# A change to a kernel

A Trainium2 kernel in Tile for eight cores. Each change is traced through the code before it is run; then its result is given, and at the end why.

## The reference

~~~python
import jax, jax.numpy as jnp
from jax import lax
import numpy as np
D_MODEL = 1024
BATCH = 1
SEQ = 256
DEPTH = 1
POOL_WIDTH = D_MODEL // 2
POOL_WINDOWS = (2, 4, 8, 16)
N_POOL_GROUPS = len(POOL_WINDOWS)
POOL_GROUP = POOL_WIDTH // N_POOL_GROUPS
N_HEADS = 8
HEAD_DIM = 64
ATTN_WIDTH = N_HEADS * HEAD_DIM
MOBA_BLOCK = 256
MOBA_TOPK = 3
Q_CHUNK = 32
D_FF = 4 * D_MODEL
N_BRANCHES = 2
IN_WIDTH = POOL_WIDTH + 3 * ATTN_WIDTH + N_BRANCHES * D_MODEL
EPS = 1e-6
NEG = -1e30
kernel_name = "hybrid_pool_moba_gated_block"
def rmsnorm(x, g):
    xf = x.astype(jnp.float32)
    y = xf * lax.rsqrt(jnp.mean(xf * xf, axis=-1, keepdims=True) + EPS) * g.astype(jnp.float32)
    return y.astype(x.dtype)
def alibi_slopes(n_heads):
    return jnp.asarray(2.0 ** (-8.0 * np.arange(1, n_heads + 1) / n_heads), dtype=jnp.float32)
def pool_mixer(p, pool_w, pool_scale):
    pf = p.astype(jnp.float32)
    B, S, _ = pf.shape
    cs = jnp.concatenate([jnp.zeros_like(pf[:, :1]), jnp.cumsum(pf, axis=1)], axis=1)
    t = jnp.arange(S)
    outs = []
    for g, w in enumerate(POOL_WINDOWS):
        sl = slice(g * POOL_GROUP, (g + 1) * POOL_GROUP)
        lo = jnp.maximum(t + 1 - w, 0)
        win_sum = cs[:, 1:, sl] - cs[:, lo, sl]
        count = jnp.minimum(t + 1, w).astype(jnp.float32)[None, :, None]
        outs.append(win_sum / count - pf[:, :, sl])
    y = jnp.stack(outs, axis=2)
    y = jnp.einsum('bsgc,gcd->bsgd', y, pool_w.astype(jnp.float32))
    y = y.reshape(B, S, POOL_WIDTH) * pool_scale.astype(jnp.float32)
    return y.astype(p.dtype)
def moba_attention(q, k, v):
    B, S, H, Dh = q.shape
    nb = -(-S // MOBA_BLOCK)
    s_pad = nb * MOBA_BLOCK
    qf = q.transpose(0, 2, 1, 3).astype(jnp.float32) * (HEAD_DIM ** -0.5)
    pad = ((0, 0), (0, 0), (0, s_pad - S), (0, 0))
    kf = jnp.pad(k.transpose(0, 2, 1, 3).astype(jnp.float32), pad)
    vf = jnp.pad(v.transpose(0, 2, 1, 3).astype(jnp.float32), pad)
    kb = kf.reshape(B, H, nb, MOBA_BLOCK, Dh)
    vb = vf.reshape(B, H, nb, MOBA_BLOCK, Dh)
    slope = alibi_slopes(H)[None, :, None, None]
    t = jnp.arange(S)
    qblk = t // MOBA_BLOCK
    k_sel = min(MOBA_TOPK, nb - 1)
    if k_sel > 0:
        kmean = jnp.mean(kb, axis=3)
        gate = jnp.einsum('bhsd,bhnd->bhsn', qf, kmean)
        past = jnp.arange(nb)[None, :] < qblk[:, None]
        gate = jnp.where(past[None, None], gate, NEG)
        _, sel = lax.top_k(gate, k_sel)
    else:
        sel = jnp.zeros((B, H, S, 0), dtype=jnp.int32)
    n_chunks = S // Q_CHUNK
    q_c = qf.reshape(B, H, n_chunks, Q_CHUNK, Dh).transpose(2, 0, 1, 3, 4)
    sel_c = sel.reshape(B, H, n_chunks, Q_CHUNK, k_sel).transpose(2, 0, 1, 3, 4)
    bi = jnp.arange(B)[:, None, None]
    hi = jnp.arange(H)[None, :, None]
    kpos_in = jnp.arange(MOBA_BLOCK)
    def chunk_attn(args):
        c, qc, selc = args
        tq = c * Q_CHUNK + jnp.arange(Q_CHUNK)
        own = (c * Q_CHUNK) // MOBA_BLOCK
        k_own = lax.dynamic_slice_in_dim(kf, own * MOBA_BLOCK, MOBA_BLOCK, axis=2)
        v_own = lax.dynamic_slice_in_dim(vf, own * MOBA_BLOCK, MOBA_BLOCK, axis=2)
        ks = own * MOBA_BLOCK + kpos_in
        dist = (tq[:, None] - ks[None, :]).astype(jnp.float32)
        s_own = jnp.einsum('bhqd,bhkd->bhqk', qc, k_own) - slope * dist[None, None]
        s_own = jnp.where((ks[None, :] <= tq[:, None])[None, None], s_own, NEG)
        scores = [s_own]
        idxs = []
        for j in range(k_sel):
            idx = selc[..., j]
            kg = kb[bi, hi, idx]
            kpos = idx[..., None] * MOBA_BLOCK + kpos_in
            d = (tq[None, None, :, None] - kpos).astype(jnp.float32)
            s = jnp.einsum('bhqd,bhqkd->bhqk', qc, kg) - slope * d
            s = jnp.where((idx < own)[..., None], s, NEG)
            scores.append(s)
            idxs.append(idx)
        p = jax.nn.softmax(jnp.concatenate(scores, axis=-1), axis=-1)
        out = jnp.einsum('bhqk,bhkd->bhqd', p[..., :MOBA_BLOCK], v_own)
        for j, idx in enumerate(idxs):
            vg = vb[bi, hi, idx]
            pj = p[..., (j + 1) * MOBA_BLOCK:(j + 2) * MOBA_BLOCK]
            out = out + jnp.einsum('bhqk,bhqkd->bhqd', pj, vg)
        return out
    out = lax.map(chunk_attn, (jnp.arange(n_chunks), q_c, sel_c))
    out = out.transpose(1, 0, 3, 2, 4).reshape(B, S, H * Dh)
    return out.astype(q.dtype)
def setup_float32(seed: int = 0) -> dict:
    key = jax.random.key(0)
    ks = jax.random.split(key, 16)
    f32 = jnp.float32
    def nrm(k, shape, fan_in):
        return jax.random.normal(k, shape, f32) * (fan_in ** -0.5)
    def gain(k, shape):
        return 1.0 + 0.02 * jax.random.normal(k, shape, f32)
    L = DEPTH
    return {
        "x": jax.random.normal(ks[0], (BATCH, SEQ, D_MODEL), f32),
        "norm_mix_pre": gain(ks[1], (L, D_MODEL)),
        "w_in": nrm(ks[2], (L, D_MODEL, IN_WIDTH), D_MODEL),
        "b_gate": 0.01 * jax.random.normal(ks[3], (L, N_BRANCHES * D_MODEL), f32),
        "pool_w": nrm(ks[4], (L, N_POOL_GROUPS, POOL_GROUP, POOL_GROUP), POOL_GROUP),
        "pool_scale": gain(ks[5], (L, POOL_WIDTH)),
        "w_branch_pool": nrm(ks[6], (L, POOL_WIDTH, D_MODEL), POOL_WIDTH),
        "w_branch_attn": nrm(ks[7], (L, ATTN_WIDTH, D_MODEL), ATTN_WIDTH),
        "w_out": nrm(ks[8], (L, D_MODEL, D_MODEL), D_MODEL),
        "norm_mix_post": gain(ks[9], (L, D_MODEL)),
        "norm_mlp_pre": gain(ks[10], (L, D_MODEL)),
        "w_up": nrm(ks[11], (L, D_MODEL, D_FF), D_MODEL),
        "w_down": nrm(ks[12], (L, D_FF, D_MODEL), D_FF),
        "norm_mlp_post": gain(ks[13], (L, D_MODEL)),
    }
def reference_float32(x, norm_mix_pre, w_in, b_gate, pool_w, pool_scale, w_branch_pool, w_branch_attn, w_out,
              norm_mix_post, norm_mlp_pre, w_up, w_down, norm_mlp_post):
    B, S, _ = x.shape
    h = x
    o_q = POOL_WIDTH
    o_k = o_q + ATTN_WIDTH
    o_v = o_k + ATTN_WIDTH
    o_g = o_v + ATTN_WIDTH
    for l in range(DEPTH):
        u = rmsnorm(h, norm_mix_pre[l])
        z = u @ w_in[l]
        p = z[..., :o_q]
        q = z[..., o_q:o_k].reshape(B, S, N_HEADS, HEAD_DIM)
        k = z[..., o_k:o_v].reshape(B, S, N_HEADS, HEAD_DIM)
        v = z[..., o_v:o_g].reshape(B, S, N_HEADS, HEAD_DIM)
        g = z[..., o_g:] + b_gate[l]
        g_pool, g_attn = g[..., :D_MODEL], g[..., D_MODEL:]
        y_pool = pool_mixer(p, pool_w[l], pool_scale[l]) @ w_branch_pool[l]
        y_attn = moba_attention(q, k, v) @ w_branch_attn[l]
        m = jax.nn.sigmoid(g_pool) * y_pool + jax.nn.sigmoid(g_attn) * y_attn
        h = h + rmsnorm(m @ w_out[l], norm_mix_post[l])
        u2 = rmsnorm(h, norm_mlp_pre[l])
        a = jnp.square(jax.nn.relu(u2 @ w_up[l]))
        h = h + rmsnorm(a @ w_down[l], norm_mlp_post[l])
    return h
_drawn_inputs = setup_float32
def setup_float32(seed=0):
    import zlib
    import numpy as np
    out = dict(_drawn_inputs(seed))
    spreads = {}
    factors = {'norm_mix_pre': 3.095,
     'b_gate': 23.742,
     'pool_scale': 10.784,
     'norm_mix_post': 10.387,
     'norm_mlp_pre': 44.023,
     'norm_mlp_post': 54.194}
    for name, (base, spread) in spreads.items():
        noise = np.random.default_rng([zlib.crc32(name.encode()), seed]).standard_normal(out[name].shape)
        drawn = base * np.exp(spread * noise) if base else spread * noise
        out[name] = __import__('jax').numpy.asarray(drawn.astype(out[name].dtype))
    for name, factor in factors.items():
        out[name] = (out[name] * factor).astype(out[name].dtype)
    return out
def setup_inputs():
    return {k: jnp.asarray(v).astype(jnp.bfloat16) for k, v in setup_float32(0).items()}
def reference(**inputs):
    out = reference_float32(**{k: v.astype(jnp.float32) for k, v in inputs.items()})
    return jax.tree.map(lambda v: v.astype(jnp.bfloat16), out)
~~~

## The kernel

This version passes the check below. Lines that stand in the diff are not repeated here, as marked.

~~~python
import numpy as np
import ml_dtypes
import concourse.bass as bass
from concourse import mybir
BF = mybir.dt.bfloat16
F32 = mybir.dt.float32
OP = mybir.AluOpType
AF = mybir.ActivationFunctionType
AX = mybir.AxisListType
ET = mybir.EngineType
GROUPS = [list(range(8))]
EPS = 1e-6
def input_shard_spec():
# ... lines 14 to 19 stand in the diff
def _tables():
    bf = ml_dtypes.bfloat16
    t = np.arange(256)
    p = np.arange(128)
    band = np.zeros((8, 128, 272), dtype=np.float32)
    aug = np.zeros((8, 2, 2, 256), dtype=np.float32)
    cf = np.zeros((8, 128, 18), dtype=np.float32)
    for c in range(8):
        w = 2 ** (c // 2 + 1)
        cnt = np.minimum(t + 1, w).astype(np.float32)
        s = t[:, None]
        full = ((s <= t[None, :]) & (s > t[None, :] - w)).astype(np.float32)
        full -= np.diag(cnt)
        full /= w
        band[c, :, 0:144] = full[0:128, 0:144]
        band[c, :, 144:272] = full[128:256, 128:256]
        slope = 2.0 ** -(c + 1)
        aug[c, 0, 0] = slope
        aug[c, 0, 1] = t
        aug[c, 1, 0] = -slope * t
        aug[c, 1, 1] = 1.0
        cf[c, :, 0:16] = 1.0
        cf[c, 0:64, 0:16] = (w / cnt)[None, 0:16]
        cf[c, :, 16] = 0.125 if c == 1 else 1.0
    tab = np.concatenate([band.astype(bf), cf.view(bf)], axis=2)
    return tab, aug.astype(bf)
def kernel(tc, ins, outs):
    nc = tc.nc
    tab_np, aug_np = _tables()
    tab_d = nc.inline_tensor(tab_np, name="ctab_band")
    aug_d = nc.inline_tensor(aug_np, name="ctab_aug")
    def after(dma, other):
        tc.add_manual_dep(
            dma.ins, other.ins.name,
            mybir.DependencyInfo(mybir.DependencyClass.Sync, mybir.DependencyReason.DATA), reason="load order")
    with tc.sbuf_pool(name="sb", bufs=1) as P, tc.psum_pool(name="ps", bufs=1) as PS, tc.manual_schedule(
        engines={ET.PE, ET.Activation, ET.DVE, ET.SP}
    ):
        cnt = [0]
        def bank(tag, shape, dt=F32):
            cnt[0] += 1
            return PS.tile(shape, dt, tag=tag, bufs=1, name=f"{tag}_{cnt[0]}")
        def sb(name, shape, dt=F32):
# ... lines 63 to 73 stand in the diff
        win = {}
        for k0, kn in ((0, 2), (2, 2), (4, 2), (6, 2)):
            wt = sb(f"win{k0}", [128, kn, 512], BF)
            nc.sync.dma_start(out=wt[:], in_=win_v[:, k0 : k0 + kn, :])
            for i in range(kn):
                win[k0 + i] = wt[:, i, :]
        ident = sb("ident", [128, 128], BF)
        mask = sb("mask", [128, 128], BF)
        nc.gpsimd.memset(ident[:], 0.0)
        nc.gpsimd.affine_select(out=ident[:], in_=ident[:], compare_op=OP.not_equal, fill=1.0, base=0,
                                pattern=[[-1, 128]], channel_multiplier=1)
        nc.gpsimd.memset(mask[:], 0.0)
        nc.gpsimd.affine_select(out=mask[:], in_=mask[:], compare_op=OP.is_ge, fill=-1e30, base=0,
                                pattern=[[-1, 128]], channel_multiplier=1)
        fw = sb("fw", [128, 256], BF)
        nc.vector.memset(fw[:], 0.0)
        epst = sb("epst", [128, 1])
        nc.vector.memset(epst[:], EPS)
        onesb = sb("onesb", [128, 128], BF)
        nc.vector.memset(onesb[:], 1.0)
        dmy = sb("dmy", [128, 1])
        fbox = [bank("fill", [128, 512])]
        def fill(n, cols=256):
            fbank = fbox[0]
            for _ in range(n):
                nc.tensor.matmul(fbank[:, 0:cols], fw[:, 0:128], fw[:, 0:cols], start=True, stop=True, skip_group_check=True)
        def trans(out, in_, n):
# ... lines 101 to 107 stand in the diff
        a32v = a32[:].rearrange("p j t -> p (j t)")
        m32p = bank("w2", [128, 128])
        nc.tensor.matmul(m32p[:], a32v, a32v, start=True, stop=True)
        m32 = sb("m32", [128, 128])
        nc.vector.tensor_copy(m32[:], m32p[:])
        fill(2)
# ... lines 114 to 146 stand in the diff
        tab = sb("tab", [128, 308], BF)
        nc.sync.dma_start(out=tab[:], in_=tab_d[pidr, :, :].rearrange("o p f -> (o p) f"))
        band = tab[:, 0:272]
        cf = tab[:, 272:308].bitcast(F32)
        poolw = sb("poolw", [128, 4, 128], BF)
        nc.sync.dma_start(out=poolw[:], in_=ins["pool_w"][0].rearrange("g (c b) d -> (g c) b d", b=4))
        aug = sb("aug", [2, 2, 256], BF)
        nc.sync.dma_start(out=aug[:], in_=aug_d[pidr, :, :, :].rearrange("o p a f -> (o p) a f"))
        wbp = sb("wbp", [128, 4, 2, 64], BF)
        for r in range(2):
# ... lines 157 to 172 stand in the diff
            lhsT = win[k].rearrange("p (q b) -> p b q", b=4)[:, b, :]
# ... lines 174 to 179 stand in the diff
            if k == 2:
                for h in range(2):
# ... lines 182 to 200 stand in the diff
            n = 0
            ze = {}
            for b in range(4):
                zmm(b, 5)
                zmm(b, 6)
                zmm(b, 7)
                ze[b] = nc.vector.tensor_tensor(out=zT[:, b, :], in0=zps[b][:], in1=rstd[:], op=OP.mult)
                n += bc(zr[b::4], zT[:, b, :], remote_sem=sem[0], rearrange="R (S a) t -> S a R t")
            cc.wait_inc(sem[0], n, acquire=[zr[:]])
            wba = sb("wba", [128, 8, 2, 64], BF)
            for r in range(2):
                d = nc.sync.dma_start(
                    out=wba[0:64, :, r, :],
# ... lines 214 to 222 stand in the diff
            pwp = bank("mm0", [128, 4, 128], BF)
            for b in range(4):
                trans(pwp[:, b, :], poolw[:, b, :], 128)
            pwT = sb("pwT", [128, 512], BF)
            nc.vector.tensor_tensor(
                out=pwT[:].rearrange("p (g c b) -> p b g c", g=4, b=4), in0=pwp[:].rearrange("p b (g c) -> p b g c", g=4),
# ... lines 229 to 236 stand in the diff
                w = 128 * (i + 1)
                qs = slice(128 * i, 128 * i + 128)
                nc.tensor.matmul(S[i][:, 0:w], aug[:, 0, qs], aug[:, 1, 0:w], start=True, stop=False, skip_group_check=True)
                nc.tensor.matmul(S[i][:, qs], ident[:], mask[:], start=False, stop=False, skip_group_check=True)
            w2ps = []
            def pw_cols(e):
                return pwT[:, 64 * e : 64 * e + 64]
            def w2mm(q):
                w2p = bank(f"mm{1 + q}", [128, 4, 128])
                for e in range(4):
                    ee = 4 * q + e
                    for i in range(2):
                        nc.tensor.matmul(
                            w2p[64 * i : 64 * i + 64, e, :], pw_cols(ee),
                            wbp[:, ee // 2, :, :].rearrange("p r d -> p (r d)"), start=True, stop=True,
                            tile_position=(0, 64 * i), skip_group_check=True)
                w2ps.append(w2p)
            fbox[0] = bank("fill", [128, 512])
            fill(3)
            for i in range(2):
                w = 128 * (i + 1)
                qs = slice(128 * i, 128 * i + 128)
                nc.tensor.matmul(S[i][:, 0:w], zr[:, 1, qs], zr[:, 2, 0:w], start=False, stop=True, skip_group_check=True)
            vt = bank("mm3", [128, 4, 64], BF)
            for h in range(2):
                trans(vt[:, h, :], zr[:, 3, 128 * h : 128 * h + 128], 64)
            for h in range(2):
                trans(vt[:, 2 + h, :], zr[:, 0, 128 * h : 128 * h + 128], 64)
            w2mm(0)
            w2mm(1)
            vp = sb("vp", [128, 4, 64], BF)
            nm = [sb(f"nm{i}", [128, 1]) for i in range(2)]
            rs = [sb(f"rs{i}", [128, 1]) for i in range(2)]
            ex = [sb(f"ex{i}", [128, 256], BF) for i in range(2)]
            pr = [sb(f"pr{i}", [128, 256], BF) for i in range(2)]
            th = sb("th", [128, 2, 256])
            def gate(w):
                for r in range(2):
                    e = 2 * w + r
                    nc.scalar.activation(th[64 * r : 64 * r + 64, w, :], zr[:, 4 + e, :], AF.Tanh, scale=0.5, bias=bgT[:, e : e + 1])
            for i in range(2):
                w = 128 * (i + 1)
                nc.vector.tensor_reduce(nm[i][:], S[i][:, 0:w], AX.X, OP.max, negate=True)
                exe = nc.scalar.activation(ex[i][:, 0:w], S[i][:, 0:w], AF.Exp, bias=nm[i][:], accum_out=rs[i][:])
            nc.vector.tensor_copy(vp[:], vt[:])
            pps = bank("mm0", [128, 128])
            hi = dict(tile_position=(0, 64), skip_group_check=True)
            nc.tensor.matmul(pps[64:128, :], vp[:, 3, :], band[:, 144:272], start=True, stop=False, **hi)
            nc.tensor.matmul(pps[64:128, 0:16], vp[:, 2, :], band[:, 128:144], start=False, stop=True, **hi)
            nc.tensor.matmul(pps[0:64, :], vp[:, 2, :], band[:, 0:128], start=True, stop=True, skip_group_check=True)
            plT = sb("plT", [128, 128], BF)
            for i in range(2):
                w = 128 * (i + 1)
                nc.vector.reciprocal(rs[i][:], rs[i][:])
                nc.vector.tensor_scalar(pr[i][:, 0:w], ex[i][:, 0:w], rs[i][:], 0.5, OP.mult, OP.mult)
            pt0 = bank("w2", [128, 128], BF)
            trans(pt0[:], pr[0][:, 0:128], 128)
            fill(2)
            pT0 = sb("pT0", [128, 128], BF)
            nc.scalar.copy(pT0[:], pt0[:])
            nc.vector.tensor_tensor(out=plT[:, 0:16], in0=pps[:, 0:16], in1=cf[:, 0:16], op=OP.mult)
            pe = nc.scalar.copy(plT[:, 16:128], pps[:, 16:128])
            n = bc(pbuf[:], plT[:], remote_sem=sem[1], repeat="R p t -> S p R t")
            cc.wait_inc(sem[1], n, acquire=[pbuf[:]])
            pt1 = bank("mm3", [128, 256], BF)
            for h in range(2):
                trans(pt1[:, 128 * h : 128 * h + 128], pr[1][:, 128 * h : 128 * h + 128], 128)
            fill(2)
            ops = [bank(("w1", "w0")[i], [128, 128]) for i in range(2)]
            oT = sb("oT", [128, 128], BF)
            nc.tensor.matmul(ops[0][0:64, :], vp[:, 0, :], pT0[:], start=True, stop=True)
            oe0 = nc.scalar.copy(oT[0:64, :], ops[0][0:64, :])
            nc.scalar.copy(w2b[:, 0:4, :], w2ps[0][:])
            pT1 = sb("pT1", [128, 256], BF)
            pte = nc.vector.tensor_copy(pT1[:], pt1[:])
# ... lines 312 to 329 stand in the diff
                    for i in range(2):
                        hs = slice(64 * i, 64 * i + 64)
                        nc.tensor.matmul(
                            ps[i][:], w(hs, e), src[hs, e, :], start=(e == 0), stop=(e == 7),
                            tile_position=(64 * i, 0), skip_group_check=True)
                return ps
            yp = branch(("mm0", "mm2"), lambda hs, e: w2b[hs, e, :], pbuf)
            for i in range(2):
# ... lines 338 to 408 stand in the diff
            nc.vector.tensor_scalar(es[:], r1[:], r1[:], EPS, OP.mult, OP.mult)
# ... lines 410 to 444 stand in the diff
                            downmm(j, m)
                else:
                    for j in range(4):
                        for m in range(4):
                            downmm(j, m)
                dT = sb(f"dT{h}", [128, 4, 256], BF)
# ... lines 451 to 466 stand in the diff
                    nc.tensor.matmul(fin[h][:], rv[h][:, r, :, :].rearrange("p j t -> p (j t)"), ident[:], start=(r == 0), stop=(r == 7))
                nc.scalar.activation(junk[:, fs], fin[h][:], AF.Square, scale=c2[:], accum_out=s3[:, h : h + 1])
                nc.vector.scalar_tensor_tensor(dg[:, fs], fin[h][:], c2[:], gmlp[:, fs], OP.mult, OP.mult)
            for h in range(2):
                nc.tensor.matmul(n3[:], m32[:], s3[:, h : h + 1], start=(h == 0), stop=(h == 1))
            r3 = sb("r3", [128, 1])
            nc.scalar.activation(r3[:], n3[:], AF.Sqrt, scale=1.0 / 1024, bias=epst[:])
            nc.vector.reciprocal(r3[:], r3[:])
            fo = sb("fo", [128, 256], BF)
# ... lines 476 to 483 stand in the diff
            eng.dma_start(out=out_v[j], in_=fb[j][:])
~~~

## The check

Each version is built for the chip and then run in the instruction-level simulator with its race detector on. The run must end, and the outputs must be finite and agree with the reference within bounds. A version can fail by a data race, a semaphore race, a deadlock, NaN or inf, wrong values, a read of memory that it has not written, or a refusal by the build. The simulator fills memory that was never written with NaN and refuses most reads of bytes that still belong to an earlier tile. Tile gives a tile its slot at its first write; tiles of one tag take their slots in the order in which the code first writes them, while other ready work may be reordered; a deadlock over slots is found when the kernel is built.

## Change 1, to the kernel above

~~~diff
--- before.py
+++ after.py
@@ -14,6 +14,7 @@
     allc = ("core_a", "core_b", "hbm")
     return {
         "w_in": (None, None, allc),
+        "w_out": (None, None, allc),
         "w_up": (None, None, allc),
         "w_down": (None, allc, None),
     }
@@ -63,11 +64,12 @@
             return P.tile(shape, dt, name=name)
         x = ins["x"][0]
         xt = [sb(f"xt{h}", [128, 1024], BF) for h in range(2)]
-        vec = sb("vec", [8, 128], BF)
-        vec23 = sb("vec23", [12, 128], BF)
+        vec = sb("vec", [16, 128], BF)
+        vec23 = sb("vec23", [6, 128], BF)
         gmix = sb("gmix", [128, 256], BF)
         gmlp = sb("gmlp", [128, 256], BF)
-        nc.scalar.dma_start(out=vec[:], in_=ins["norm_mix_pre"][0].rearrange("(k p) -> k p", p=128))
+        nc.scalar.dma_start(out=vec[0:8, :], in_=ins["norm_mix_pre"][0].rearrange("(k p) -> k p", p=128))
+        nc.scalar.dma_start(out=vec[8:16, :], in_=ins["norm_mlp_pre"][0].rearrange("(k p) -> k p", p=128))
         for h in range(2):
             nc.sync.dma_start(out=xt[h][:], in_=x[128 * h : 128 * h + 128, :])
         win_v = ins["w_in"][0].rearrange("(k p) n -> p k n", p=128)
@@ -101,7 +103,6 @@
             nc.tensor.transpose(out, in_, ident[0:n, 0:n])
         nc.scalar.activation(dmy[:], epst[:], AF.Sqrt)
         nc.gpsimd.dma_start(out=vec23[0:4, :], in_=ins["pool_scale"][0].rearrange("(k p) -> k p", p=128))
-        nc.gpsimd.dma_start(out=vec23[4:12, :], in_=ins["norm_mlp_pre"][0].rearrange("(k p) -> k p", p=128))
         fill(7)
         a32 = sb("a32", [32, 4, 32], BF)
         nc.vector.tensor_copy(a32[:], ident[0:32, 0:32].unsqueeze(1).to_broadcast([32, 4, 32]))
@@ -114,33 +115,29 @@
         xg = sb("xg", [128, 8, 256], BF)
         xsq = sb("xsq", [128, 1024], BF)
         sx = sb("sx", [128, 2])
-        g1ps = bank("mm0", [128, 8], BF)
-        g1T = sb("g1T", [128, 8])
-        trans(g1ps[:], vec[:], 8)
+        g1ps = bank("mm0", [128, 16], BF)
+        g1T = sb("g1T", [128, 16])
+        g2T = g1T[:, 8:16]
+        trans(g1ps[:], vec[:], 16)
         nc.vector.tensor_copy(g1T[:], g1ps[:])
         srt = sb("srt", [128, 2])
-        late = []
+        xtp = []
         for h in range(2):
             ts = slice(128 * h, 128 * h + 128)
-            tl = [
-                (0, 2, bank(("mm1", "mm2")[h], [128, 2, 128], BF)),
-                (2, 3, bank(f"w{h}", [128, 3, 128], BF)),
-                (5, 3, bank(("w2", "fill")[h], [128, 3, 128], BF)),
-            ]
+            tp = bank(f"w{h}", [128, 8, 128], BF)
+            xtp.append(tp)
             nc.scalar.activation(xsq[:], xt[h][:], AF.Square, accum_out=sx[:, h : h + 1])
-            for k0, kn, tp in tl:
+            for k0, kn in ((0, 2), (2, 3), (5, 3)):
                 for k in range(kn):
-                    trans(tp[:, k, :], xt[h][:, 128 * (k0 + k) : 128 * (k0 + k) + 128], 128)
+                    trans(tp[:, k0 + k, :], xt[h][:, 128 * (k0 + k) : 128 * (k0 + k) + 128], 128)
                 if k0 < 5:
                     nc.vector.tensor_tensor(
-                        out=xg[:, k0 : k0 + kn, ts], in0=tp[:],
+                        out=xg[:, k0 : k0 + kn, ts], in0=tp[:, k0 : k0 + kn, :],
                         in1=g1T[:, k0 : k0 + kn].unsqueeze(2).to_broadcast([128, kn, 128]), op=OP.mult)
-                else:
-                    late.append((ts, tp))
         nc.scalar.activation(srt[:], sx[:], AF.Sqrt, scale=1.0 / 1024, bias=epst[:])
-        for ts, tp in late:
-            for k in range(3):
-                nc.scalar.activation(xg[:, 5 + k, ts], tp[:, k, :], AF.Copy, scale=g1T[:, 5 + k : 6 + k])
+        for h in range(2):
+            for k in range(5, 8):
+                nc.scalar.activation(xg[:, k, 128 * h : 128 * h + 128], xtp[h][:, k, :], AF.Copy, scale=g1T[:, k : k + 1])
         nc.vector.reciprocal(srt[:], srt[:])
         pid = nc.sync.partition_id()
         pidr = bass.ds(pid, 1)
@@ -157,16 +154,18 @@
             nc.sync.dma_start(
                 out=wbp[:, :, r, :],
                 in_=ins["w_branch_pool"][0][:, bass.ds(pid * 64 + 512 * r, 64)].rearrange("(g p) d -> p g d", p=128))
-        wo = sb("wo", [128, 8, 1024], BF)
-        wo_v = ins["w_out"][0].rearrange("(r c d) n -> r d c n", r=2, c=8)
-        def load_wo(c0, c1, ev=None):
-            for c in range(c0, c1):
-                d = nc.sync.dma_start(out=wo[:, c, :], in_=wo_v[:, :, c, :])
-                if ev is not None:
-                    after(d, ev)
+        wup_v = ins["w_up"][0].rearrange("(k p) n -> p k n", p=128)
+        wup = sb("wup", [128, 8, 512], BF)
+        def load_wup(q, ev=None):
+            d = nc.sync.dma_start(out=wup[:, 2 * q : 2 * q + 2, :], in_=wup_v[:, 2 * q : 2 * q + 2, :])
+            if ev is not None:
+                after(d, ev)
         bgr = sb("bgr", [4, 64], BF)
         nc.sync.dma_start(out=bgr[:], in_=ins["b_gate"][0].rearrange("(w c) -> w c", w=4)[:, bass.ds(pid * 64, 64)])
-        load_wo(0, 2)
+        for i, name in ((4, "norm_mix_post"), (5, "norm_mlp_pre")):
+            nc.sync.dma_start(out=vec23[i : i + 1, :], in_=ins[name][0].rearrange("(k p) -> k p", p=128)[pidr, :])
+        load_wup(0)
+        load_wup(1)
         zps = [bank(f"mm{b}", [128, 256]) for b in range(4)]
         zT = sb("zT", [128, 4, 256], BF)
         def zmm(b, k):
@@ -174,6 +173,7 @@
             nc.tensor.matmul(zps[b][:], lhsT, xg[:, k, :], start=(k == 0), stop=(k == 7))
         rps = bank("w2", [128, 256])
         rstd = sb("rstd", [128, 256])
+        xg2 = sb("xg2", [128, 8, 256], BF)
         for k in range(5):
             for b in range(4):
                 zmm(b, k)
@@ -182,19 +182,27 @@
                     dgn = sb(f"dgn{h}", [128, 128], BF)
                     nc.vector.tensor_scalar(dgn[:], ident[:], srt[:, h : h + 1], None, OP.mult)
                     nc.tensor.matmul(rps[:, 128 * h : 128 * h + 128], onesb[:], dgn[:], start=True, stop=True)
+                for h, k0, kn in ((0, 0, 8), (1, 0, 4)):
+                    nc.vector.tensor_tensor(
+                        out=xg2[:, k0 : k0 + kn, 128 * h : 128 * h + 128], in0=xtp[h][:, k0 : k0 + kn, :],
+                        in1=g2T[:, k0 : k0 + kn].unsqueeze(2).to_broadcast([128, kn, 128]), op=OP.mult)
                 nc.scalar.activation(rstd[:], rps[:], AF.Copy, scale=cf[:, 16:17])
                 nc.scalar.activation(dmy[:], epst[:], AF.Exp)
+                for k in range(4, 8):
+                    nc.scalar.activation(xg2[:, k, 128:256], xtp[1][:, k, :], AF.Copy, scale=g2T[:, k : k + 1])
         zr = sb("zr", [64, 8, 256], BF)
         pbuf = sb("pbuf", [128, 8, 128], BF)
         obuf = sb("obuf", [128, 8, 128], BF)
-        mr = sb("mr", [128, 8, 32], BF)
-        hb = [sb(f"hb{i}", [128, 8, n], BF) for i, n in enumerate((64, 64, 128))]
+        mh = [sb(f"mh{i}", [128, 8, 128], BF) for i in range(2)]
+        hb = [sb(f"hb{i}", [128, 8, 128], BF) for i in range(2)]
+        ssr = sb("ssr", [128, 8, 2])
+        mor = sb("mor", [128, 8, 32], BF)
         rv = [sb(f"rv{h}", [128, 8, 4, 32], BF) for h in range(2)]
         fb = [sb(f"fb{j}", [32, 8, 256], BF) for j in range(4)]
         with tc.collective(
             replica_groups=GROUPS,
-            shared_outs=[a[:] for a in (zr, pbuf, obuf, mr, *hb, *rv, *fb)],
-            sems=15,
+            shared_outs=[a[:] for a in (zr, pbuf, obuf, *mh, *hb, ssr, mor, *rv, *fb)],
+            sems=16,
         ) as cc:
             sem = cc.sems
             bc = cc.remote_dma_broadcast_einops
@@ -214,9 +222,10 @@
                     in_=ins["w_branch_attn"][0][:, bass.ds(pid * 64 + 512 * r, 64)].rearrange("(e p) d -> p e d", p=64))
                 after(d, ze[1])
             nc.gpsimd.tensor_copy(wba[64:128], wba[0:64])
-            load_wo(2, 5, ze[1])
+            load_wup(2, ze[1])
+            load_wup(3, ze[1])
             v2ps = bank("w2", [128, 16], BF)
-            trans(v2ps[:, 0:12], vec23[:], 12)
+            trans(v2ps[:, 0:6], vec23[:], 6)
             trans(v2ps[0:64, 12:16], bgr[:], 4)
             psT = sb("psT", [128, 4])
             nc.vector.tensor_scalar(psT[:], v2ps[:, 0:4], 0.5, None, OP.mult)
@@ -229,8 +238,10 @@
                 in1=psT[:].unsqueeze(1).unsqueeze(3).to_broadcast([128, 4, 4, 32]), op=OP.mult)
             bgT = sb("bgT", [64, 4])
             nc.vector.tensor_scalar(bgT[:], v2ps[0:64, 12:16], 0.5, None, OP.mult)
-            g2T = sb("g2T", [128, 8])
-            nc.vector.tensor_copy(g2T[:], v2ps[:, 4:12])
+            gts = sb("gts", [128, 2])
+            nc.vector.tensor_copy(gts[:], v2ps[:, 4:6])
+            gg = sb("gg", [128, 1])
+            nc.gpsimd.tensor_tensor(out=gg[:], in0=gts[:, 0:1], in1=gts[:, 1:2], op=OP.mult)
             w2b = sb("w2b", [128, 8, 128], BF)
             S = [bank(f"w{i}", [128, 256]) for i in range(2)]
             for i in range(2):
@@ -312,18 +323,26 @@
             nc.tensor.matmul(ops[1][64:128, :], vp[:, 0, :], pT1[:, 0:128], start=True, stop=False, **hi)
             nc.tensor.matmul(ops[1][64:128, :], vp[:, 1, :], pT1[:, 128:256], start=False, stop=True, **hi)
             oe = nc.vector.tensor_copy(oT[64:128, :], ops[1][64:128, :])
+            uxp = [bank("w2", [128, 2, 256])]
+            def uxmm(m, r0=0, r1=8):
+                for r in range(r0, r1):
+                    nc.tensor.matmul(uxp[m // 2][:, m % 2, :], wup[:, r, 128 * m : 128 * m + 128], xg2[:, r, :],
+                                     start=(r == 0), stop=(r == 7), skip_group_check=True)
+            uxmm(0)
             nc.vector.tensor_copy(w2b[:, 4:8, :], w2ps[1][:])
             for i in range(2):
                 hs = slice(64 * i, 64 * i + 64)
                 n = bc(obuf[hs], oT[hs, :], remote_sem=sem[2 + i], repeat="R p t -> S p R t")
                 cc.wait_inc(sem[2 + i], n, acquire=[obuf[hs]])
-            load_wo(5, 8, pte)
+            wo = sb("wo", [128, 8, 128], BF)
+            wo_v = ins["w_out"][0].rearrange("(r c d) n -> r d c n", r=2, c=8)
+            for r in range(2):
+                after(nc.sync.dma_start(out=wo[64 * r : 64 * r + 64, :, :], in_=wo_v[r]), pte)
             gate(0)
             gate(1)
             nc.scalar.activation(dmy[:], epst[:], AF.Sqrt)
             mT = sb("mT", [128, 256], BF)
             tt = [sb(f"tt{w}", [128, 256], BF) for w in range(2)]
-            fill(3)
             def branch(tags, w, src):
                 ps = [bank(t, [128, 128]) for t in tags]
                 for e in range(8):
@@ -338,71 +357,105 @@
                 ts = slice(128 * i, 128 * i + 128)
                 t0e = nc.vector.scalar_tensor_tensor(tt[0][:, ts], th[:, 0, ts], 1.0, yp[i][:], OP.add, OP.mult)
             ya = branch(("mm3", "w1"), lambda hs, e: wba[hs, e, :, :].rearrange("p r d -> p (r d)"), obuf)
+            ux = sb("ux", [128, 4, 256])
             for i in range(2):
                 ts = slice(128 * i, 128 * i + 128)
                 nc.vector.scalar_tensor_tensor(tt[1][:, ts], th[:, 1, ts], 1.0, ya[i][:], OP.add, OP.mult)
-            def late_load(**kw):
-                after(nc.sync.dma_start(**kw), t0e)
+                me = nc.vector.tensor_tensor(out=mT[:, ts], in0=tt[0][:, ts], in1=tt[1][:, ts], op=OP.add)
+                n = bc(mh[i][:], mT[:, ts], remote_sem=sem[4 + i], repeat="R p t -> S p R t")
+                cc.wait_inc(sem[4 + i], n, acquire=[mh[i][:]])
+            def late_load(ev, **kw):
+                after(nc.sync.dma_start(**kw), ev)
             xres = sb("xres", [128, 256], BF)
-            def jt(t):
-                return t[:]
-            def brows(t, name):
-                late_load(out=jt(t), in_=ins[name][0].rearrange("(j f) -> j f", j=4).unsqueeze(1).to_broadcast([4, 32, 256]))
-            brows(gmix, "norm_mix_post")
-            late_load(out=jt(xres), in_=x[bass.ds(pid * 32, 32), :].rearrange("t (j f) -> j t f", j=4))
+            def brows(ev, t, name):
+                late_load(ev, out=t[:], in_=ins[name][0].rearrange("(j f) -> j f", j=4).unsqueeze(1).to_broadcast([4, 32, 256]))
+            brows(pte, gmix, "norm_mix_post")
+            late_load(pte, out=xres[:], in_=x[bass.ds(pid * 32, 32), :].rearrange("t (j f) -> j t f", j=4))
+            uxmm(1)
+            uxp.append(bank("mm1", [128, 2, 256]))
+            for m in range(2):
+                nc.vector.tensor_copy(ux[:, m, :], uxp[0][:, m, :])
+            uxmm(2)
+            mo = [bank(t, [128, 128]) for t in ("w0", "mm0")]
+            moG = sb("moG", [128, 256], BF)
+            mob = sb("mob", [128, 256], BF)
+            sq = sb("sq", [128, 256], BF)
             for i in range(2):
                 ts = slice(128 * i, 128 * i + 128)
-                me = nc.vector.tensor_tensor(out=mT[:, ts], in0=tt[0][:, ts], in1=tt[1][:, ts], op=OP.add)
-            n = bc(mr[:], mT[:].rearrange("p (s t) -> p s t", s=8), remote_sem=sem[4], rearrange="R p S t -> S p R t")
-            cc.wait_inc(sem[4], n, acquire=[mr[:]])
-            wup_v = ins["w_up"][0].rearrange("(j h p) n -> p h j n", p=128, h=2)
-            wup = [sb(f"wup{h}", [128, 4, 512], BF) for h in range(2)]
-            for h in range(2):
-                for q in range(2 - h):
-                    nc.sync.dma_start(out=wup[h][:, 2 * q : 2 * q + 2, :], in_=wup_v[:, h, 2 * q : 2 * q + 2, :])
-            mo = bank("w0", [128, 256])
-            for c in range(8):
-                for j in range(4):
-                    nc.tensor.matmul(
-                        mo[32 * j : 32 * j + 32, :], mr[:, c, :], wo[:, c, 256 * j : 256 * j + 256],
-                        start=(c == 0), stop=(c == 7), tile_position=(0, 32 * j), skip_group_check=True)
-            junk = sb("junk", [128, 256])
-            s1 = sb("s1", [128, 1])
-            nc.scalar.activation(junk[:], mo[:], AF.Square, accum_out=s1[:])
-            fill(2)
-            n1 = bank("w1", [128, 1])
-            nc.tensor.matmul(n1[:], m32[:], s1[:], start=True, stop=True)
-            fill(3)
-            mg = sb("mg", [128, 256])
-            nc.vector.tensor_tensor(out=mg[:], in0=mo[:], in1=gmix[:], op=OP.mult)
-            r1 = sb("r1", [128, 1])
-            nc.scalar.activation(r1[:], n1[:], AF.Sqrt, scale=1.0 / 1024, bias=epst[:])
-            h1b = sb("h1b", [128, 256], BF)
-            hT = sb("hT", [128, 2, 128], BF)
-            for h in range(2):
-                fs = slice(128 * h, 128 * h + 128)
-                nc.vector.scalar_tensor_tensor(h1b[:, fs], xres[:, fs], r1[:], mg[:, fs], OP.mult, OP.add)
-            for h in range(2):
-                fs = slice(128 * h, 128 * h + 128)
-                htp = bank(("w2", "mm1")[h], [128, 128], BF)
-                trans(htp[:], h1b[:, fs], 128)
-                for i, j0, jn in (((0, 0, 2), (1, 2, 2)), ((2, 0, 4),))[h]:
-                    js = slice(32 * j0, 32 * (j0 + jn))
-                    he = nc.vector.tensor_tensor(
-                        out=hT[:, h, js].rearrange("p (j t) -> p j t", j=jn),
-                        in0=htp[:, js].rearrange("p (j t) -> p j t", j=jn),
-                        in1=g2T[:].rearrange("p (j h) -> p h j", h=2)[:, h, j0 : j0 + jn].unsqueeze(2).to_broadcast([128, jn, 32]), op=OP.mult)
-                    n = bc(hb[i][:], hT[:, h, js], remote_sem=sem[6 + i], repeat="R p f -> S p R f")
-                    cc.wait_inc(sem[6 + i], n, acquire=[hb[i][:]])
-            after(nc.sync.dma_start(out=wup[1][:, 2:4, :], in_=wup_v[:, 1, 2:4, :]), he)
+                for c in range(8):
+                    nc.tensor.matmul(mo[i][:], wo[:, c, :], mh[i][:, c, :], start=(c == 0), stop=(c == 7))
+                he = nc.vector.tensor_scalar(moG[:, ts], mo[i][:], gg[:], None, OP.mult)
+                n = bc(hb[i][:], moG[:, ts], remote_sem=sem[6 + i], repeat="R p t -> S p R t")
+                cc.wait_inc(sem[6 + i], n, acquire=[hb[i][:]])
+                nc.scalar.activation(sq[:, ts], mo[i][:], AF.Square)
+                nc.scalar.copy(mob[:, ts], mo[i][:])
+            nc.vector.tensor_copy(ux[:, 2, :], uxp[1][:, 0, :])
+            uxmm(3, 0, 4)
+            ssp = bank("w1", [128, 2])
+            for i in range(2):
+                nc.tensor.matmul(ssp[:, i : i + 1], sq[:, 128 * i : 128 * i + 128], onesb[:, 0:1], start=True, stop=True, skip_group_check=True)
+            uxmm(3, 4, 8)
+            ss = sb("ss", [128, 2])
+            nc.vector.tensor_copy(ss[:], ssp[:])
+            n = bc(ssr[:], ss[:], remote_sem=sem[8], repeat="R p t -> S p R t")
+            cc.wait_inc(sem[8], n, acquire=[ssr[:]])
+            n = bc(mor[:], mob[:].rearrange("p (s t) -> p s t", s=8), remote_sem=sem[9], rearrange="R p S t -> S p R t")
+            cc.wait_inc(sem[9], n, acquire=[mor[:]])
+            nc.scalar.copy(ux[:, 3, :], uxp[1][:, 1, :])
             wdn = [sb(f"wdn{i}", [128, 2, 1024], BF) for i in range(2)]
             wdn_v = ins["w_down"][0].rearrange("(m p) n -> p m n", p=128)
             for i in range(2):
                 for q in range(2):
                     d = nc.sync.dma_start(out=wdn[i][:, q, :], in_=wdn_v[:, 2 * i + q, :])
                     after(d, he)
-            brows(gmlp, "norm_mlp_post")
-            fill(7)
+            brows(he, gmlp, "norm_mlp_post")
+            sv = sb("sv", [128, 2])
+            nc.vector.tensor_reduce(sv[:], ssr[:].rearrange("p r i -> p i r"), AX.X, OP.add)
+            nc.scalar.activation(sv[:], sv[:], AF.Sqrt, scale=1.0 / 1024, bias=epst[:])
+            dgs = sb("dgs", [128, 2, 128], BF)
+            for i in range(2):
+                nc.vector.tensor_scalar(dgs[:, i, :], ident[:], sv[:, i : i + 1], None, OP.mult)
+            aps = [bank(t, [128, 256]) for t in ("w0", "mm0", "w2", "mm1")]
+            aT = sb("aT", [128, 4, 256], BF)
+            def upmm(m, i):
+                for r in range(8):
+                    nc.tensor.matmul(
+                        aps[m][:, 128 * i : 128 * i + 128], wup[:, r, 128 * m : 128 * m + 128], hb[i][:, r, :],
+                        start=(r == 0), stop=False, skip_group_check=True)
+            mot = bank("mm3", [128, 256])
+            upmm(0, 0)
+            upmm(1, 0)
+            for r in range(8):
+                j, h = r // 2, r % 2
+                nc.tensor.matmul(
+                    mot[32 * j : 32 * j + 32, 128 * h : 128 * h + 128], mor[:, r, :], ident[:],
+                    start=True, stop=True, tile_position=(0, 32 * j), skip_group_check=True)
+            mots = sb("mots", [128, 256])
+            nc.scalar.copy(mots[:], mot[:])
+            junk = sb("junk", [128, 256])
+            s1 = sb("s1", [128, 1])
+            nc.scalar.activation(junk[:], mots[:], AF.Square, accum_out=s1[:])
+            upmm(2, 0)
+            sbc = bank("mm2", [128, 256])
+            for i in range(2):
+                nc.tensor.matmul(sbc[:, 128 * i : 128 * i + 128], onesb[:], dgs[:, i, :], start=True, stop=True, skip_group_check=True)
+            uxs = sb("uxs", [128, 4, 256], BF)
+            for m in range(4):
+                nc.vector.tensor_tensor(out=uxs[:, m, :], in0=sbc[:], in1=ux[:, m, :], op=OP.mult)
+            upmm(3, 0)
+            mg = sb("mg", [128, 256])
+            nc.vector.tensor_tensor(out=mg[:], in0=mots[:], in1=gmix[:], op=OP.mult)
+            ru = [sb(f"ru{m}", [128, 256]) for m in range(4)]
+            r1 = sb("r1", [128, 1])
+            for m in range(4):
+                upmm(m, 1)
+                nc.tensor.matmul(aps[m][:], ident[:], uxs[:, m, :], start=False, stop=True, skip_group_check=True)
+                nc.scalar.activation(ru[m][:], aps[m][:], AF.Relu)
+                nc.vector.tensor_tensor(out=aT[:, m, :], in0=aps[m][:], in1=ru[m][:], op=OP.mult)
+                if m == 0:
+                    n1 = bank("w1", [128, 1])
+                    nc.tensor.matmul(n1[:], m32[:], s1[:], start=True, stop=True)
+                    nc.scalar.activation(r1[:], n1[:], AF.Sqrt, scale=1.0 / 1024, bias=epst[:])
             h1 = sb("h1", [128, 256])
             nc.vector.scalar_tensor_tensor(h1[:], xres[:], r1[:], mg[:], OP.mult, OP.add)
             es = sb("es", [128, 1])
@@ -410,35 +463,20 @@
             nc.vector.reciprocal(r1[:], r1[:])
             s2 = sb("s2", [128, 1])
             nc.scalar.activation(junk[:], h1[:], AF.Square, accum_out=s2[:])
-            aps = [bank(f"mm{m}", [128, 256]) for m in range(4)]
-            aT = sb("aT", [128, 4, 256], BF)
-            def upmm(m, h, j):
-                rhs = hb[2][:, :, 32 * j : 32 * j + 32] if h else hb[j // 2][:, :, 32 * (j % 2) : 32 * (j % 2) + 32]
-                nc.tensor.matmul(
-                    aps[m][:].rearrange("p (r t) -> p r t", r=8), wup[h][:, j, 128 * m : 128 * m + 128], rhs,
-                    start=(h == 0 and j == 0), stop=(h == 1 and j == 3))
-            for j in range(4):
-                for m in range(4):
-                    upmm(m, 0, j)
-                if j == 1:
+            nc.scalar.activation(h1[:], h1[:], AF.Copy, scale=r1[:])
+            for h in range(2):
+                if h == 0:
+                    dpp = [bank(t, [128, 2, 256]) for t in ("mm2", "mm3")]
+                    dps = [dpp[j % 2][:, j // 2, :] for j in range(4)]
+                else:
+                    dps = [bank(t, [128, 256])[:] for t in ("w0", "mm0", "w2", "mm1")]
                     n2 = bank("w1", [128, 1])
                     nc.tensor.matmul(n2[:], m32[:], s2[:], start=True, stop=True)
                     c2 = sb("c2", [128, 1])
-                    nc.vector.tensor_scalar(c2[:], n2[:], 1.0 / 1024, es[:], OP.mult, OP.add)
-                    nc.vector.reciprocal(c2[:], c2[:])
-                    nc.scalar.activation(h1[:], h1[:], AF.Copy, scale=r1[:])
-            ru = [sb(f"ru{m}", [128, 256]) for m in range(4)]
-            for m in range(4):
-                for j in range(4):
-                    upmm(m, 1, j)
-                nc.scalar.activation(ru[m][:], aps[m][:], AF.Relu)
-                nc.vector.tensor_tensor(out=aT[:, m, :], in0=aps[m][:], in1=ru[m][:], op=OP.mult)
-            for h in range(2):
-                dps = [bank(((("w0", "w1", "w2", "fill"), ("mm0", "mm1", "mm2", "mm3"))[h])[j], [128, 256]) for j in range(4)]
                 def downmm(j, m):
                     c0 = 256 * j + 128 * h
                     nc.tensor.matmul(
-                        dps[j][:], wdn[m // 2][:, m % 2, c0 : c0 + 128], aT[:, m, :], start=(m == 0), stop=(m == 3))
+                        dps[j], wdn[m // 2][:, m % 2, c0 : c0 + 128], aT[:, m, :], start=(m == 0), stop=(m == 3), skip_group_check=True)
                 if h == 0:
                     for m in range(4):
                         for j in range(4):
@@ -451,16 +489,18 @@
                 n = 0
                 for j in range(4):
                     if j % 2 == 1:
-                        nc.scalar.copy(dT[:, j, :], dps[j][:])
+                        nc.scalar.copy(dT[:, j, :], dps[j])
                     else:
-                        nc.vector.tensor_copy(dT[:, j, :], dps[j][:])
+                        nc.vector.tensor_copy(dT[:, j, :], dps[j])
                     n += bc(rv[h][:, :, j, :], dT[:, j, :].rearrange("p (s t) -> p s t", s=8),
-                            remote_sem=sem[9 + h], rearrange="R p S t -> S p R t")
-                cc.wait_inc(sem[9 + h], n, acquire=[rv[h][:]])
+                            remote_sem=sem[10 + h], rearrange="R p S t -> S p R t")
+                cc.wait_inc(sem[10 + h], n, acquire=[rv[h][:]])
+            nc.vector.tensor_scalar(c2[:], n2[:], 1.0 / 1024, es[:], OP.mult, OP.add)
+            nc.vector.reciprocal(c2[:], c2[:])
             s3 = sb("s3", [128, 2])
             dg = sb("dg", [128, 256])
-            fin = [bank(f"w{h}", [128, 128]) for h in range(2)]
-            n3 = bank("w2", [128, 1])
+            fin = [bank(("w1", "fill")[h], [128, 128]) for h in range(2)]
+            n3 = bank("mm3", [128, 1])
             for h in range(2):
                 fs = slice(128 * h, 128 * h + 128)
                 for r in range(8):
@@ -476,8 +516,8 @@
             nc.vector.scalar_tensor_tensor(fo[:], dg[:], r3[:], h1[:], OP.mult, OP.add)
             for j in range(4):
                 js = slice(32 * j, 32 * j + 32)
-                n = bc(fb[j][:], fo[js, :], remote_sem=sem[11 + j], repeat="R p f -> S p R f")
-                cc.wait_inc(sem[11 + j], n, acquire=[fb[j][:]])
+                n = bc(fb[j][:], fo[js, :], remote_sem=sem[12 + j], repeat="R p f -> S p R f")
+                cc.wait_inc(sem[12 + j], n, acquire=[fb[j][:]])
         out_v = outs[0][0].rearrange("(r t) (j f) -> j t r f", t=32, f=256)
         for j in range(4):
             eng = nc.sync if j % 2 == 0 else nc.scalar
~~~

### Trace

1. Hunks in order.
- Shard spec: `w_out` is split over cores on its last axis.
- `vec` grows to 16 rows and `vec23` shrinks to 6; `g1T` becomes [128,16] and `g2T` its second half.
- The x transposes go to two whole banks, `w0` and `w1`, as `xtp`; late copies read `xtp`.
- `load_wo` is replaced by `load_wup`; `vec23` rows 4 and 5 are loaded by `pidr`.
- `xg2` is new, filled on DVE and ACT at k == 2.
- Shared outputs become `mh`, `hb`, `ssr`, `mor` in place of `mr` and the three `hb`; 16 semaphores.
- `gts`, `gg` are new; `uxmm` uses banks `w2` and `mm1`; `wo` becomes [128,8,128].
- Two `mh` broadcasts, `mo` in `w0`/`mm0`, `moG`, `sq`, `mob`, `ssp` in `w1`.
- The up projection is rewritten with `aps` in `w0`,`mm0`,`w2`,`mm1`; `mot` in `mm3`, `sbc` in `mm2`.
- Down projection: the first half packs four outputs into two banks; `fin` in `w1`/`fill`, `n3` in `mm3`.

2. Do the vectors arrive under the right names? `vec[0:8]` and `vec[8:16]` are both loaded before `trans(g1ps[:], vec[:], 16)`. `g1T` columns 8..15 are norm_mlp_pre. `vec23` rows 0..3 hold pool_scale, and rows 4 and 5 this core's 128 entries of norm_mix_post and norm_mlp_pre. The transpose writes `v2ps` columns 0..5; reads are 0:4, 4:6 and 12:16, all written. Columns 6..11 are never read. `gg` is a GpSimd product of two SBUF columns, which is legal.

3. Do the x banks hold? `bank(f"w{h}", [128, 8, 128], BF)` is 8·128·2 = 2048 bytes, one bank. All eight k slots are transposed before the reads. For h = 0 the DVE op covers k 0..7; for h = 1 DVE covers 0..3 and ACT 4..7, so all of `xg2` is written. The next tiles of `w0`/`w1` are `S`, written later in code order, so their slots wait for these readers. Closed.

4. Does the reorganised w_out have the right shape? With the new spec its last axis is 128, so `wo_v[r]` is [64,8,128], as is `wo[64*r : 64*r + 64, :, :]`. Core c broadcasts mT rows (r,d), features 512r+64c+d, which matches `(r c d)`. `mo[i]` therefore is [128 own features, 128 tokens]. `hb[i][:, r, :]` holds features 128r.., which pairs with `wup[:, r, ...]`. For `mor`, r = 0 lands in j=0,h=0; r = 3 in j=1,h=1 (256+128 = 384 = 3·128); r = 7 in j=3,h=1. Agrees.

5. Semaphores: indices 0; 1; 2,3; 4,5; 6,7; 8; 9; 10,11; 12..15. The last is 11+1+3 = 15, inside `sems=16`. No index is shared between two streams, and each `wait_inc` names its buffer.

6. Is `uxmm` safe with two outputs in one bank? `uxp[0]` is [128,2,256] fp32 = 2048 bytes. `uxmm(0)` runs r 0..7 completely before `uxmm(1)` starts. The start of the second clears the bits of the first, whose data stay and are only read. `uxmm(3, 0, 4)` and `uxmm(3, 4, 8)` are separated by `ssp` matmuls in `w1`, another bank, so its open group is undisturbed. Closed.

7. Does `aps` have the same property? `upmm(m, i)` writes `aps[m][:, 128 * i : 128 * i + 128]` with `start=(r == 0), stop=False`. Each `aps[m]` is 1 KiB in one bank.
For m = 0: `upmm(0, 0)` starts at r = 0, sets bits of columns 0..127 and sums r 0..7 there. Later `upmm(0, 1)` starts at r = 0 on columns 128..255. By the PSUM page of the Trainium skill, a starting matmul clears the written bits over the whole 2 KiB bank on the quadrants it writes, not only its columns. Both outputs use all 128 partitions. So bits 0..127 go clear and 128..255 are set.
Then `nc.tensor.matmul(aps[m][:], ident[:], uxs[:, m, :], start=False, ...)` covers columns 0..255. On 128..255 it adds; on 0..127 the bit is clear, so it overwrites the sum of eight matmuls with `uxs`.

8. Is there a line that reorders or restores this? Both halves are same-engine writes to overlapping bank state. PE order is manual and follows the code: `upmm(0,0)`, `upmm(1,0)`, `upmm(2,0)`, `upmm(3,0)`, then for each m `upmm(m, 1)` and the identity matmul. No reader saves columns 0..127 in between. `skip_group_check=True` disables the group check. For m = 3 the sequence is the same. So tokens 0..127 get relu(uxs)² without the `hb[0]` part, finite but lacking the whole attention/pool contribution.

9. Does the first down half repeat it? `dps = [dpp[j % 2][:, j // 2, :] ...]` puts j = 0,2 in `mm2` and j = 1,3 in `mm3`. The loop is m outer, j inner. m=0: j=0 starts `mm2` columns 0..255; j=2 starts columns 256..511 and clears the bits of j=0. m=1, j=0 has start False and finds clear bits, so it overwrites the m=0 term; m=2 and m=3 add. Likewise j=1 loses m=0 to j=3. Outputs j=0,1 of h=0 thus lack one of four terms on every core. The second half uses four separate banks and is intact.

10. Other late tags: `ssp`, `n1`, `n2`, `fin[0]` follow each other on `w1`; `n2` is read into `c2` before `fin[0]`'s first write. `n3` on `mm3` follows the copies of `dpp[1]`. `fin[1]` on `fill` follows the fillers. The DVE products each have one PSUM input (`sbc` with `ux`, `aps` with `ru`). No wait cycle or illegal operand is seen.

11. Weighing: two places open two accumulation groups in one bank with a start between, on every schedule. Nothing becomes NaN, since overwriting leaves finite numbers, and each read byte is written. The post-MLP norm gain is large, so the lost terms reach the output strongly. The forecast is finite but wrong values, first in `aps`; doubt remains over any unseen line.

Verdict before the run: it gives wrong values (chance of passing: 15 in 100).

### Result

The version gave wrong values.

~~~text
AssertionError: relative error 8.907629e-01 > 2e-2
assert 0.8907629449719614 < 0.02
~~~

## Trying a fix

Steps 7 to 9 found this fault. The check's 0.8907629449719614 against 0.02 fits `aps` losing its `hb[0]` sums and `dps` losing one term for j = 0 and 1. In each `aps` bank and each `dpp` bank, in this issue order, only the first starting matmul may clear the bits; both places need that.

~~~diff
--- before.py
+++ after.py
@@ -422,5 +422,5 @@
                     nc.tensor.matmul(
                         aps[m][:, 128 * i : 128 * i + 128], wup[:, r, 128 * m : 128 * m + 128], hb[i][:, r, :],
-                        start=(r == 0), stop=False, skip_group_check=True)
+                        start=(r == 0 and i == 0), stop=False, skip_group_check=True)
             mot = bank("mm3", [128, 256])
             upmm(0, 0)
@@ -477,5 +477,5 @@
                     c0 = 256 * j + 128 * h
                     nc.tensor.matmul(
-                        dps[j], wdn[m // 2][:, m % 2, c0 : c0 + 128], aT[:, m, :], start=(m == 0), stop=(m == 3), skip_group_check=True)
+                        dps[j], wdn[m // 2][:, m % 2, c0 : c0 + 128], aT[:, m, :], start=(m == 0 and (h == 1 or j < 2)), stop=(m == 3), skip_group_check=True)
                 if h == 0:
                     for m in range(4):
~~~

The first start clears the whole bank, so the second output's first matmul finds clear bits and overwrites stale data; later matmuls add to both outputs. This relies on PE following code order, with `i == 0` before `i == 1` and `j < 2` first in each bank. No tile, wait or count changes. The remaining risk is a numerical slip elsewhere, such as bf16 rounding in `dgs` or `uxs`, hidden by the large error; it seems small. Chance of passing: 88 in 100.

The patched version passed the check.

The pass confirms that the two `start` expressions together cure the wrong values and that no second fault fails the check; the patched version was not run on a chip. It does not show how much of the error came from `aps` and how much from `dps`, since neither hunk was run alone. The patch changes flags only: it adds no order and gives up neither the bank packing nor any overlap. The printed lines show no further place to mend.

## Why change 1 failed

The rule is on the PSUM page of the Trainium skill: a starting matmul clears the written bits, not the data, over its whole 2 KiB bank on the quadrants it writes, and a later matmul without the flag overwrites where a bit is clear. Before the change, each `aps[m]` had one start, over all 256 columns, and each `dps[j]` had a bank of its own. By that page, a chip would return wrong numbers without an error.

The trace in hindsight. Step 7 decided it, and step 9 found the second place; the patched version changes both `start` expressions and passes. That pass settles the doubt left in step 11 over unseen lines: they hold no further fault that the check finds. Step 6 rightly closes `uxmm`, since each half there is complete before the next start and no later matmul accumulates onto it. Step 3 is loose in one sentence: all eight slots are transposed before the `xg2` reads, but the DVE products into `xg` read slots 0 to 4 before slots 5 to 7 are transposed. Each slot is read after its own transpose, so nothing unwritten is read.

To carry over. When a change packs two matmul outputs into one PSUM bank, list every start flag in that bank in issue order and check that no matmul has to add to a sum whose bits a neighbour's start on the same quadrants has cleared. The first matmul of an output may go without the flag where an earlier start has cleared its bits, as in the patch.
